# A change to a kernel

A Trainium2 kernel in raw Bass. Each change is traced through the code before it is run; then its result is given, and at the end why.

## The inputs

From the reference program:

~~~python
D_MODEL = 1024
BATCH = 1
SEQ = 256
DEPTH = 1
EPS = 1e-5
NEG_INF = -1e30
A_HEADS = 8
A_HEAD_DIM = 64
A_WIDTH = A_HEADS * A_HEAD_DIM
A_PATTERNS = ((128, 1), (512, 4), (2048, 16))
A_QBLOCK = 64
B_HEADS = 8
B_NOPE = 64
B_ROPE = 32
B_V = 64
B_WIDTH = B_HEADS * B_V
Q_LORA = 256
KV_LORA = 128
ROPE_THETA = 10000.0
B_QBLOCK = 128
OFF_QA = 0
OFF_KA = OFF_QA + A_WIDTH
OFF_VA = OFF_KA + A_WIDTH
OFF_CQ = OFF_VA + A_WIDTH
OFF_CKV = OFF_CQ + Q_LORA
OFF_KR = OFF_CKV + KV_LORA
OFF_GA = OFF_KR + B_ROPE
OFF_GB = OFF_GA + D_MODEL
IN_COLS = OFF_GB + D_MODEL
N_EXPERTS = 32
TOP_K = 4
D_EXPERT = D_MODEL
SWIGLU_LIMIT = 7.0
SWIGLU_ALPHA = 1.702
MOE_BLOCK = 256
kernel_name = "hybrid_dilated_mla_moe_encoder"
_drawn_inputs = setup_inputs
def setup_inputs(seed: int = 0) -> dict:
    key = jax.random.key(seed)
    ks = jax.random.split(key, 20)
    n = jax.random.normal
    f = jnp.float32
    return {
        "x": n(ks[0], (BATCH, SEQ, D_MODEL), f),
        "norm1_g": 1.0 + 0.02 * n(ks[1], (DEPTH, D_MODEL), f),
        "w_in": n(ks[2], (DEPTH, D_MODEL, IN_COLS), f) * D_MODEL ** -0.5,
        "q_a_norm_g": 1.0 + 0.02 * n(ks[3], (DEPTH, Q_LORA), f),
        "kv_a_norm_g": 1.0 + 0.02 * n(ks[4], (DEPTH, KV_LORA), f),
        "w_uq": n(ks[5], (DEPTH, Q_LORA, B_HEADS, B_NOPE + B_ROPE), f) * Q_LORA ** -0.5,
        "w_uk": n(ks[6], (DEPTH, KV_LORA, B_HEADS, B_NOPE), f) * KV_LORA ** -0.5,
        "w_uv": n(ks[7], (DEPTH, KV_LORA, B_HEADS, B_V), f) * KV_LORA ** -0.5,
        "w_a_out": n(ks[8], (DEPTH, A_WIDTH, D_MODEL), f) * A_WIDTH ** -0.5,
        "w_b_out": n(ks[9], (DEPTH, B_WIDTH, D_MODEL), f) * B_WIDTH ** -0.5,
        "w_o": n(ks[10], (DEPTH, D_MODEL, D_MODEL), f) * D_MODEL ** -0.5,
        "norm2_g": 1.0 + 0.02 * n(ks[11], (DEPTH, D_MODEL), f),
        "w_router": n(ks[12], (DEPTH, D_MODEL, N_EXPERTS), f) * D_MODEL ** -0.5,
        "b_router": 0.01 * n(ks[13], (DEPTH, N_EXPERTS), f),
        "w_gate_up": n(ks[14], (DEPTH, N_EXPERTS, D_MODEL, 2 * D_EXPERT), f) * D_MODEL ** -0.5,
        "b_gate_up": 0.02 * n(ks[15], (DEPTH, N_EXPERTS, 2 * D_EXPERT), f),
        "w_down": n(ks[16], (DEPTH, N_EXPERTS, D_EXPERT, D_MODEL), f) * D_EXPERT ** -0.5,
        "b_down": 0.02 * n(ks[17], (DEPTH, N_EXPERTS, D_MODEL), f),
        "final_g": 1.0 + 0.02 * n(ks[18], (D_MODEL,), f),
    }
def setup_inputs(seed=0):
    import zlib
    import numpy as np
    out = dict(_drawn_inputs(seed))
    spreads = {}
    factors = {'q_a_norm_g': 8.0,
     'kv_a_norm_g': 5.21,
     'b_gate_up': 5.153,
     'b_down': 24.136,
     'final_g': 24.584,
     'norm2_g': 3.252,
     'b_router': 4.075}
    for name, (base, spread) in spreads.items():
        noise = np.random.default_rng([zlib.crc32(name.encode()), seed]).standard_normal(out[name].shape)
        drawn = base * np.exp(spread * noise) if base else spread * noise
        out[name] = __import__('jax').numpy.asarray(drawn.astype(out[name].dtype))
    for name, factor in factors.items():
        out[name] = (out[name] * factor).astype(out[name].dtype)
    return out
~~~

## The kernel

This version passes the check below. Parts that the changes do not touch are left out, as marked.

~~~python
import math
from contextlib import ExitStack
import numpy as np
import concourse.bass as bass
from concourse import mybir
F32 = mybir.dt.float32
I32 = mybir.dt.int32
ALU = mybir.AluOpType
ACT = mybir.ActivationFunctionType
AX_X = mybir.AxisListType.X
P = 128
D = 1024
SEQ = 256
TT = SEQ // P
KT = D // P
# ... lines 16 to 18 left out
AW = HEADS * HD
NOPE, ROPE = 64, 32
# ... lines 21 to 23 left out
OFF_LATENT = 3 * AW
OFF_GATES = OFF_LATENT + LATENT
SCALE_A = HD ** -0.5
SCALE_B = QK_B ** -0.5
# ... lines 28 to 30 left out
E = 32
TOP = 4
F = D
LIMIT, ALPHA = 7.0, 1.702
CAP = 64
ROUNDS = SEQ // CAP
BANK = 512
SLOT = 2048
RING = 24
LATE = 16
FRONT = [("latent", 2), ("qk", 4), ("v", 2), ("uq", 1), ("uk", 1), ("uv", 1), ("gates", 8), ("out", 4), ("wo", 4)]
FIRST = {}
for _name, _n in FRONT:
    FIRST[_name] = sum(n for _, n in FRONT[:len(FIRST)])
N_FRONT = sum(n for _, n in FRONT)
UP_SLOTS = KT
DOWN_SLOTS = KT // 2
PER_EXPERT = UP_SLOTS + DOWN_SLOTS
PAIR = RING // PER_EXPERT
SPAN = 4
TURNS = E // PAIR
UNROLL = 2 * PAIR
def constants():
# ... lines 54 to 60 left out
    slot = np.arange(CAP)
    slots = np.tile(slot, (P, 1))
    before = (p[:, None] < p[None, :]).astype(np.float32)
    ones = np.ones((P, P))
# ... lines 65 to 69 left out
    parts = {"ident": ident, "slots": slots, "fold": fold, "cos": rope_cos, "sin": rope_sin, "before": before,
             "ones": ones, "dist": dist, "log_count": log_count}
    at, place = 0, {}
    for name, a in parts.items():
        place[name] = (at, a.shape[1])
        at += a.shape[1]
    return np.concatenate([a.astype(np.float32) for a in parts.values()], 1), place
def rows_of(w, per):
    k, n = w.shape[0] // P, w.shape[1]
    return w.reshape(k // per, per, P, n).transpose(0, 2, 1, 3).reshape(k // per, P, per * n)
def pack_front(w_in, w_uq, w_uk, w_uv, w_a_out, w_b_out, w_o):
    slots = list(rows_of(w_in[:, OFF_LATENT:OFF_GATES], 4)) + list(rows_of(w_in[:, 0:2 * AW], 2))
    slots += list(rows_of(w_in[:, 2 * AW:3 * AW], 4))
    slots += list(rows_of(w_uq.reshape(Q_RANK, -1), 2)) + [w_uk.reshape(KV_RANK, -1), w_uv.reshape(KV_RANK, -1)]
    for g in range(8):
        slots += list(rows_of(w_in[:, OFF_GATES + g * 2 * P:OFF_GATES + (g + 1) * 2 * P], KT))
# ... lines 86 to 92 stand in the diff
    return packed
def pack_experts(w_gate_up, w_down):
    ups = w_gate_up.reshape(E, KT // SPAN, SPAN, P, 2 * F).transpose(0, 1, 3, 2, 4).reshape(-1, P, SPAN * SLOT)
    downs = w_down.reshape(E, KT, P, D).transpose(0, 2, 1, 3).reshape(-1, P, SPAN * SLOT)
    return np.ascontiguousarray(ups), np.ascontiguousarray(downs)
def build(nc, x, norm1_g, q_a_norm_g, kv_a_norm_g, norm2_g, w_router, b_router, b_gate_up, b_down, final_g,
          front_slots, up_units, down_units, table, out):
    place = constants()[1]
    table_width = sum(n for _, n in place.values())
    fixed_width, front_width = place["cos"][0], place["dist"][0]
    with ExitStack() as ctx:
# ... lines 104 to 115 left out
        sums = sb("sums", [P, 16])
# ... lines 117 to 119 left out
        places = sb("places", [P, TT, ROUNDS * E])
# ... lines 121 to 135 left out
        scrap = held(0, TT, D)
        xrow = view("x", 0, TT, D)
# ... lines 138 to 149 left out
        gateT = view("g", 0, 2 * KT, SEQ)
        x2T = view("g", 2048, KT, SEQ)
# ... lines 152 to 166 left out
        pick = held(5120, TT, 2 * CAP)
# ... lines 168 to 173 left out
        router_w = held(3456, KT, E)
        router_b = held(3712, E)
        part_rows = held(3744, TT, P)
        logits, struck = (held(4096 + n * TT * (E + TOP), TT, E + TOP) for n in range(2))
        best, strike = (held(4240 + n * TT * 8, TT, 8) for n in range(2))
        chosen, expo = (held(4272 + n * TT * E, TT, E) for n in range(2))
# ... lines 180 to 187 left out
        slots, before, ones, fold = (cst(n) for n in ("slots", "before", "ones", "fold"))
        ps = ctx.enter_context(nc.psum_tensor("ps", [P, 8, BANK], F32))
        GATE, UP, Y, MIX = 4, 5, 6, 7
# ... lines 191 to 194 left out
        opened = sem("sums_opened")
        loaded = [sem(f"slot_loaded{s}") for s in range(RING)]
        grouped = [sem(f"group_loaded{g}") for g in range(RING // SPAN)]
        freed = sem("ring_freed")
        squares, power, ms = sem("squares"), sem("power"), sem("mean_squares")
# ... lines 200 to 208 left out
        s_done, max_ready, dve_step = sem("scores_done"), sem("max_ready"), sem("dve_step")
# ... lines 210 to 214 left out
        wo_done = sem("wo_done")
        x2_ready, x2_sq, h2_ready = sem("x2_ready"), sem("x2_squares"), sem("h2_ready")
        x2T_ps, x2T_v, x2T_a = sem("x2T_ps"), sem("x2T_vector"), sem("x2T_scalar")
        router_ready = sem("router_ready")
        part_done, part_ready, logit_done, top_ready, expo_ready = sem("part_done"), sem("part_ready"), sem("logit_done"), sem("top_ready"), sem("expo_ready")
        chosen_ready, rout_ready, count_done = sem("chosen_ready"), sem("rout_ready"), sem("count_done")
        first_gates, first_ps, down_bias_in = sem("first_gates"), sem("first_ps"), sem("down_bias_loaded")
        over_ready, moe_zero = sem("over_ready"), sem("moe_zero")
        pick_ready, gated_ready, gathered, gathered_low, xT_ready, xT_high = (sem(n) for n in ("pick_ready", "gated_ready", "gathered", "gathered_low", "xT_ready", "xT_high"))
        gT_done, gT_ready, up_done, clamped, sig_ready = (sem(n) for n in ("gatedT_done", "gatedT_ready", "up_done", "clamped", "sig_ready"))
        act_ready, actT_done, actT_ready, y_ready = (sem(n) for n in ("act_ready", "actT_done", "actT_ready", "y_ready"))
# ... lines 226 to 238 left out
        def slot(n, *shape):
            return shaped(ring[:, n % LATE, 0:int(np.prod(shape))], *shape)
        def front_loads(at):
            return len(range(at, N_FRONT, LATE)) if at < LATE else 0
        def through(name):
            return FIRST[name] + dict(FRONT)[name]
        def homes(pair, high):
            if pair % 2:
                return xT[:, 2:4] if high else xT[:, 0:2]
            return xT[:, 1:4:2] if high else xT[:, 0:3:2]
# ... lines 249 to 252 left out
        def _(sp):
# ... lines 254 to 259 left out
            for t in range(TT):
                sp.dma_start(xrow[:, t:t + 1, :], x_rows[:, t:t + 1, :]).then_inc(s_x[t], 16)
            with nc.allow_non_contiguous_dma(reason="norm weights as columns, 1k words"):
                sp.dma_start(g1[:, :], norm1_g[0].rearrange("(k p) -> p k", p=P)).then_inc(s_g1, 16)
            for n, (dst, src) in enumerate(front):
                if n >= LATE:
                    sp.wait_ge(freed, n - LATE + 1)
                sp.dma_start(dst, src).then_inc(loaded[n % LATE], 16)
# ... lines 268 to 272 left out
            def expert_load(i, at):
                g, part = divmod(at, SPAN)
                sp.dma_start(ring[:, at:at + 1, :], unit(i, g)[:, :, part * SLOT:(part + 1) * SLOT]).then_inc(loaded[at], 16)
            def after_front(ats):
                for at in ats:
                    sp.wait_ge(freed, max(range(at, N_FRONT, LATE)) + 1)
                    expert_load(0, at)
            after_front(range(11, 16))
            after_front(range(0, 2))
            sp.wait_ge(s_done, 2 * HEADS)
            for at in (16, 17):
                expert_load(0, at)
            after_front(range(2, 3))
            sp.wait_ge(pv_done, HEADS)
            for at in (18, 19):
                expert_load(0, at)
            after_front(range(3, 7))
            sp.wait_ge(ab_done, KT)
            expert_load(0, 20)
            after_front(range(7, 11))
# ... lines 293 to 307 stand in the diff
                    group_load(i, g)
            for at in range(RING):
                fine_load(TURNS - 1, at)
            sp.wait_ge(freed, N_FRONT + (TURNS - 1) * RING + PER_EXPERT + 1)
            sp.dma_start(gf, final_g.rearrange("(a d) -> a d", a=1).to_broadcast([P, D])).then_inc(s_gf, 16)
            sp.wait_ge(freed, N_FRONT + E * PER_EXPERT)
            sp.wait_ge(over_ready, 1)
            any_over = sp.value_load(over[0:1, ROUNDS * E:ROUNDS * E + 1])
            with sp.If(any_over > 0):
                done = sp.alloc_register("over_done_sp")
                sp.reg_mov(done, 0)
                with sp.Fori(1, ROUNDS) as r:
                    with sp.Fori(0, E) as e:
                        need = sp.value_load(over[0:1, bass.ds(r * E + e, 1)])
                        with sp.If(need > 0):
# ... lines 323 to 325 left out
                            sp.wait_ge(scattered, k + 1)
                            for j in range(UP_SLOTS // SPAN):
                                sp.dma_start(ring[:, SPAN * j:SPAN * (j + 1), :], up_rows[:, bass.ds(row + j, 1), :]).then_inc(v_loaded, 16)
                            for j in range(DOWN_SLOTS // SPAN):
                                at = UP_SLOTS + SPAN * j
                                sp.dma_start(ring[:, at:at + SPAN, :], down_rows[:, bass.ds(low + j, 1), :]).then_inc(v_loaded, 16)
# ... lines 332 to 335 left out
        def _(pool):
            pool.memset(eps[:, :], -0.5).then_inc(zeroed, 1)
            pool.wait_ge(zeroed, 1)
            for t in range(TT):
                pool.wait_ge(ms, t + 1)
                pool.tensor_tensor(sums[:, 2 + t:3 + t], sums[:, 2 + t:3 + t], eps[:, 0:1], ALU.pow).then_inc(power, 1)
# ... lines 342 to 344 left out
            pool.tensor_tensor(sums[:, 8:12], sums[:, 8:12], eps[:, 0:4], ALU.pow).then_inc(power, 1)
            steps = 0
            def turn(rows, a, b, heads):
                nonlocal steps
                half = ROPE // 2
# ... lines 350 to 353 left out
                pool.tensor_tensor(a, rows, c, ALU.mult).then_inc(pool_step, 1)
                pool.tensor_tensor(b, rows, s, ALU.mult).then_inc(pool_step, 1)
# ... lines 356 to 369 left out
            for k in range(HEADS):
                if k >= 2:
                    pool.wait_ge(max_ready, k - 1)
                pool.tensor_scalar(bias_a[:, k % 2, :], dist, -2.0 ** (-8.0 * (k + 1) / HEADS), None, ALU.mult).then_inc(pool_step, 1)
                steps += 1
                pool.wait_ge(pool_step, steps)
                pool.tensor_tensor(bias_a[:, k % 2, :], bias_a[:, k % 2, :], log_count, ALU.add).then_inc(biased, 1)
# ... lines 377 to 383 left out
            for n in range(2 * TT):
                t = n % TT
                pool.wait_ge(ms, 4 + n)
                pool.tensor_tensor(sums[:, 2 + t:3 + t], sums[:, 2 + t:3 + t], eps[:, 0:1], ALU.pow).then_inc(power, 1)
# ... lines 388 to 390 left out
        def _(act):
            act.dma_start(ident, table[:, 0:P]).then_inc(s_ident, 16)
            for t in range(TT):
                act.wait_ge(s_x[t], 16)
                act.activation(scrap[:, t, 0:BANK], xrow[:, t, 0:BANK], ACT.Square, scale=D ** -0.5,
                               accum_out=sums[:, 12 + 2 * t:13 + 2 * t]).then_inc(squares, 1)
            act.wait_ge(s_g1, 16)
            act.wait_ge(squares, TT)
            for j in (2, 3):
                act.wait_ge(hT_ps, j + 1)
                for k in range(2):
                    last = act.activation(hT[:, 2 * j + k, :], ps[:, j, k * SEQ:(k + 1) * SEQ], ACT.Copy,
                                          scale=g1[:, 2 * j + k:2 * j + k + 1])
# ... lines 404 to 411 left out
            act.dma_start(router_w, w_router[0].rearrange("(k p) e -> p k e", p=P)).then_inc(s_mid, 16)
            act.dma_start(router_b, b_router[0:1, :].to_broadcast([P, E])).then_inc(s_mid, 16)
            for t in range(TT):
                act.wait_ge(freed, through("latent"))
                act.activation(cn[:, t, 0:Q_RANK], ps[:, 4 + t, 0:Q_RANK], ACT.Square, accum_out=sums[:, 4 + t:5 + t])
                act.activation(cn[:, t, Q_RANK:], ps[:, 4 + t, Q_RANK:Q_RANK + KV_RANK], ACT.Square,
                               accum_out=sums[:, 6 + t:7 + t]).then_inc(lat_sq, 1)
            act.wait_ge(freed, through("qk"))
# ... lines 420 to 423 left out
            def exps(k):
                act.wait_ge(max_ready, k + 1)
                for t in range(TT):
                    src, scale = (probs[:, k % 2, t, :], 1.0) if k < HEADS else (ps[:, k % 2, t * SEQ:(t + 1) * SEQ], SCALE_B)
                    last = act.activation(probs[:, k % 2, t, :], src, ACT.Exp, bias=soft[:, k % 2, t:t + 1], scale=scale,
                                          accum_out=soft[:, k % 2, 2 + t:3 + t])
# ... lines 430 to 435 left out
            act.wait_ge(freed, through("v"))
# ... lines 437 to 439 left out
            for p in range(HEADS // 2):
# ... lines 441 to 445 left out
                if p < 2:
                    act.wait_ge(*((uq_half, 1), (freed, through("uq")))[p])
                    act.activation(qb[:, p, 0:5 * QK_B], ps[:, 6, 0:5 * QK_B], ACT.Copy)
                    act.activation(qb[:, p, 5 * QK_B:], ps[:, 7, 0:3 * QK_B], ACT.Copy).then_inc(qb_ready, 1)
                else:
                    act.wait_ge(freed, through(("uk", "uv")[p - 2]))
# ... lines 452 to 462 left out
            act.dma_start(xrow[:, :, :], x_rows).then_inc(s_xagain, 16)
            exps(HEADS)
            exps(HEADS + 1)
            for k in range(HEADS, 2 * HEADS):
                take_probsT(k)
                if k + 2 < 2 * HEADS:
                    exps(k + 2)
            for q in range(4):
                act.dma_start(up_bias[q * E:(q + 1) * E, :], b_gate_up[0][:, q * BANK:(q + 1) * BANK]).then_inc(s_bias, 16)
            act.dma_start(g2, norm2_g[0:1, :].to_broadcast([P, D])).then_inc(s_bias, 16)
            act.wait_ge(cleared, 2)
            for n in range(2):
                act.dma_start(y_e[n * CAP:n * CAP + E, :], b_down[0][:, n * BANK:(n + 1) * BANK]).then_inc(down_bias_in, 16)
# ... lines 476 to 488 stand in the diff
                act.wait_ge(top_ready, t + 1)
                last = act.activation(expo[:, t, :], logits[:, t, 0:E], ACT.Exp, bias=sums[:, 12 + t:13 + t])
            last.then_inc(expo_ready, 1)
            act.activation(warm[:, 1:2], eps[:, 0:1], ACT.Sigmoid)
            def take_gatedT(b, bank=MIX):
                return act.activation(gatedT[:, b].rearrange("p a b -> p (a b)"), ps[:, bank, 0:TT * P], ACT.Copy)
            def take_xT(pair, high, bank=UP):
# ... lines 496 to 504 stand in the diff
                    act.wait_ge(gT_done, e + 1)
                    take_gatedT(u % 2).then_inc(gT_ready, 1)
                    act.wait_ge(clamped, e + 1)
                    act.activation(sig, gate_c, ACT.Sigmoid, scale=ALPHA).then_inc(sig_ready, 1)
                    if not (isinstance(i, int) and e >= E - PAIR):
                        act.wait_ge(gathered, e + 2)
                        take_xT(u // PAIR + 1, u % PAIR).then_inc(xT_ready, 1)
                    act.wait_ge(freed, i * (UNROLL * PER_EXPERT) + (N_FRONT + (u + 1) * PER_EXPERT))
                    act.activation(y_e, ps[:, Y, :], ACT.Copy).then_inc(y_ready, 1)
            with act.Fori(0, E // UNROLL - 1) as i:
                experts(i)
            experts(E // UNROLL - 1)
            act.wait_ge(over_ready, 1)
            any_over = act.value_load(over[0:1, ROUNDS * E:ROUNDS * E + 1])
            with act.If(any_over > 0):
                done = act.alloc_register("over_done_act")
                act.reg_mov(done, 0)
                with act.Fori(1, ROUNDS) as r:
                    with act.Fori(0, E) as e:
                        need = act.value_load(over[0:1, bass.ds(r * E + e, 1)])
                        with act.If(need > 0):
                            k = act.snap(done)
                            act.wait_ge(v_gathered, k + 1)
                            act.activation(xT_over, ps[:, MIX, :].rearrange("p (k s) -> p k s", k=KT), ACT.Copy).then_inc(v_xT, 1)
                            act.wait_ge(v_gTd, k + 1)
                            take_gatedT(0).then_inc(v_gT, 1)
                            act.wait_ge(v_cl, k + 1)
                            act.activation(sig, gate_c, ACT.Sigmoid, scale=ALPHA).then_inc(v_sig, 1)
                            act.wait_ge(v_yd, k + 1)
                            act.activation(y_e, ps[:, Y, :], ACT.Copy).then_inc(v_y, 1)
# ... lines 535 to 538 left out
            for t in range(TT):
                for n in range(2):
                    act.wait_ge(*((first_banks, 1), (first_banks, 2), (first_banks, 3), (scattered, 1))[2 * t + n])
                    act.activation(h2[:, t, n * BANK:(n + 1) * BANK], ps[:, 2 * t + n, :], ACT.Square, scale=D ** -0.5,
                                   accum_out=sums[:, 4 + 2 * t + n:5 + 2 * t + n]).then_inc(fin_sq, 1)
            for m in range(2 * TT):
                t, a = m // 2, m % 2 * BANK
                act.wait_ge(fin_ready, m + 1)
                act.dma_start(out_rows[:, t:t + 1, a:a + BANK], final[:, t:t + 1, a:a + BANK]).then_inc(s_out, 16)
            act.wait_ge(s_out, 16 * 2 * TT)
        @block.vector
        def _(dve):
            step = [0]
            def step_wait():
                dve.wait_ge(dve_step, step[0])
            def stepped(ins):
                ins.then_inc(dve_step, 1)
                step[0] += 1
            for t in range(TT):
# ... lines 558 to 560 left out
                step_wait()
                dve.wait_ge(squares, t + 1)
                dve.scalar_tensor_tensor(out=sums[:, 2 + t:3 + t], in0=sums[:, 12 + 2 * t:13 + 2 * t], scalar=EPS,
                                         in1=sums[:, 13 + 2 * t:14 + 2 * t], op0=ALU.add, op1=ALU.add).then_inc(ms, 1)
                dve.wait_ge(power, t + 1)
                dve.tensor_scalar(xs[:, t, :], xrow[:, t, :], sums[:, 2 + t:3 + t], None, ALU.mult).then_inc(xs_ready, 1)
            dve.wait_ge(s_g1, 16)
            for j in (0, 1):
                dve.wait_ge(hT_ps, j + 1)
                dve.tensor_tensor(hT[:, 2 * j:2 * j + 2, :], ps[:, j, :].rearrange("p (a b) -> p a b", a=2),
                                  g1[:, 2 * j:2 * j + 2].unsqueeze(2).to_broadcast([P, 2, SEQ]), ALU.mult).then_inc(hT_v, 1)
            dve.wait_ge(lat_sq, TT)
            stepped(dve.tensor_scalar(sums[:, 8:10], sums[:, 4:6], 1.0 / Q_RANK, EPS, ALU.mult, ALU.add))
            dve.tensor_scalar(sums[:, 10:12], sums[:, 6:8], 1.0 / KV_RANK, EPS, ALU.mult, ALU.add).then_inc(ms, 1)
# ... lines 575 to 577 left out
            dve.wait_ge(power, 3)
# ... lines 579 to 582 left out
            dve.wait_ge(freed, through("qk"))
# ... lines 584 to 593 left out
            dve.tensor_scalar(cT[:, 2, :], ps[:, 5, 0:SEQ], gkv[:, 0:1], None, ALU.mult).then_inc(cT_ready, 1)
            def maxes(k):
                dve.wait_ge(s_done, k + 1)
                b = k % 2
                if k < HEADS:
                    dve.wait_ge(biased, k + 1)
                    for t in range(TT):
                        at = P * (TT - 1 - t)
# ... lines 602 to 605 left out
                step_wait()
                dve.tensor_scalar(soft[:, b, 0:2], soft[:, b, 6:8], -1.0 if k < HEADS else -SCALE_B, None, ALU.mult).then_inc(max_ready, 1)
            def norms(k):
# ... lines 609 to 611 left out
                step_wait()
# ... lines 613 to 618 left out
            def take_gates(g):
                dve.wait_ge(freed, FIRST["gates"] + g + 1)
                dve.tensor_copy(gateT[:, 2 * g:2 * g + 2, :], ps[:, 6 + g % 2, :].rearrange("p (a b) -> p a b", a=2)).then_inc(gz_ready, 1)
# ... lines 622 to 639 left out
            dve.tensor_tensor(router_w, router_w, g2_col[:, :].unsqueeze(2).to_broadcast([P, KT, E]), ALU.mult).then_inc(router_ready, 1)
# ... lines 641 to 648 left out
            take_o(7)
            for d in range(KT):
                dve.wait_ge(ab_done, d + 1)
                dve.wait_ge(gates_on, d % 4 + 1)
                stepped(dve.tensor_tensor(gateT[:, d:d + KT + 1:KT, :], gateT[:, d:d + KT + 1:KT, :],
                                          ps[:, d % 4, :].rearrange("p (a b) -> p a b", a=2), ALU.mult))
                step_wait()
                dve.tensor_tensor(gateT[:, d, :], gateT[:, d, :], gateT[:, KT + d, :], ALU.add).then_inc(merged, 1)
            dve.wait_ge(s_const, 32)
            dve.wait_ge(s_xagain, 16)
            dve.wait_ge(s_bias, 16 * 5)
# ... lines 660 to 677 stand in the diff
                                                 in1=router_b[:, :], op0=ALU.mult, op1=ALU.add))
                step_wait()
                stepped(dve.max(best[:, t, :], logits[:, t, 0:E]))
                step_wait()
                stepped(dve.tensor_copy(strike[:, t, 0:TOP], best[:, t, 0:TOP]))
                dve.tensor_scalar(sums[:, 12 + t:13 + t], best[:, t, 0:1], -1.0, None, ALU.mult).then_inc(top_ready, 1)
                step_wait()
                stepped(dve.match_replace(struck[:, t, :], strike[:, t, :], logits[:, t, :], -BIG))
                step_wait()
                dve.tensor_scalar(chosen[:, t, :], struck[:, t, 0:E], -BIG, None, ALU.is_equal).then_inc(chosen_ready, 1)
            def normed(t, n):
# ... lines 689 to 716 stand in the diff
                return last
            def build_gated(b, e, je):
                for t in range(TT):
                    dve.tensor_scalar(gated[:, b, t, :].rearrange("p (n s) -> p n s", n=2), slots.unsqueeze(1).to_broadcast([P, 2, CAP]), places[:, t, bass.ds(je, 1)], routing[:, t, bass.ds(e, 1)],
                                      ALU.is_equal, ALU.mult)
                return dve.tensor_copy(expert_row[:, b, :], fold[:, bass.ds(e, 1)].to_broadcast([P, CAP]))
            def clamp_gate():
# ... lines 724 to 734 stand in the diff
                stepped(dve.tensor_scalar(over[0:1, r * E:(r + 1) * E], counts[0:1, TT * E:(TT + 1) * E], float(CAP * r), None, ALU.is_gt))
            stepped(dve.tensor_reduce(sums[0:1, 14:15], counts[0:1, TT * E:(TT + 1) * E], AX_X, ALU.max))
# ... lines 737 to 743 stand in the diff
            stepped(dve.tensor_reduce(sums[:, 4:6], expo[:, :, :], AX_X, ALU.add))
            step_wait()
            stepped(dve.reciprocal(sums[:, 6:8], sums[:, 4:6]))
            step_wait()
            for t in range(TT):
                last = dve.tensor_scalar(routing[:, t, 0:E], expo[:, t, :], sums[:, 6 + t:7 + t], None, ALU.mult)
            last.then_inc(rout_ready, 1)
            dve.wait_ge(rout_ready, 1)
            dve.wait_ge(moe_zero, 4)
            for n in range(2):
                a = n * CAP
# ... lines 755 to 757 left out
            dve.wait_ge(first_ps, 1)
            build_gated(1, 1, 1).then_inc(gated_ready, 1)
            with dve.Fori(0, E // UNROLL) as i:
                for u in range(UNROLL):
                    e = i * UNROLL + u
                    if u % PAIR == 0:
                        dve.wait_ge(gathered, e + 1)
                        build_picks(0, e + PAIR)
                        build_picks(1, e + PAIR + 1).then_inc(pick_ready, 1)
                    dve.wait_ge(up_done, e + 1)
                    clamp_up().then_inc(clamped2, 1)
                    dve.wait_ge(freed, i * (UNROLL * PER_EXPERT) + (N_FRONT + u * PER_EXPERT + UP_SLOTS))
# ... lines 770 to 772 left out
                    dve.scalar_tensor_tensor(out=up_c, in0=up_c, scalar=1.0, in1=gate_c, op0=ALU.add, op1=ALU.mult).then_inc(raised, 1)
                    dve.wait_ge(raised, e + 1)
                    dve.wait_ge(sig_ready, e + 1)
                    dve.tensor_tensor(act_v, up_c, sig, ALU.mult).then_inc(act_ready, 1)
                    dve.wait_ge(actT_done, e + 1)
                    dve.tensor_copy(actT, ps[:, MIX, :]).then_inc(actT_ready, 1)
# ... lines 779 to 781 left out
            with dve.If(any_over > 0):
# ... lines 783 to 785 left out
                with dve.Fori(1, ROUNDS) as r:
                    with dve.Fori(0, E) as e:
                        need = dve.value_load(over[0:1, bass.ds(r * E + e, 1)])
                        with dve.If(need > 0):
# ... lines 790 to 798 left out
                            dve.scalar_tensor_tensor(out=up_c, in0=up_c, scalar=1.0, in1=gate_c, op0=ALU.add, op1=ALU.mult).then_inc(v_raised, 1)
                            dve.wait_ge(v_raised, k + 1)
                            dve.wait_ge(v_sig, k + 1)
                            dve.tensor_tensor(act_v, up_c, sig, ALU.mult).then_inc(v_act, 1)
                            dve.wait_ge(v_aTd, k + 1)
                            dve.tensor_copy(actT, ps[:, MIX, :]).then_inc(v_aT, 1)
# ... lines 805 to 808 left out
            def last_norm(t, n):
                dve.wait_ge(power, 6 + t)
                dve.scalar_tensor_tensor(out=final[:, t, n * BANK:(n + 1) * BANK], in0=ps[:, 2 * t + n, :], scalar=sums[:, 2 + t:3 + t],
                                         in1=gf[:, n * BANK:(n + 1) * BANK], op0=ALU.mult, op1=ALU.mult).then_inc(fin_ready, 1)
# ... lines 813 to 822 left out
        def _(pe):
            def arrived(n):
                pe.wait_ge(loaded[n % LATE], 16 * (n // LATE + 1))
# ... lines 826 to 885 left out
            for k in range(KT):
# ... lines 887 to 896 left out
                if k % 4 == 3:
                    last.then_inc(freed, 1)
            def latent_part(n):
# ... lines 900 to 902 left out
                if n < 2:
# ... lines 904 to 907 left out
                    last.then_inc((uq_half, freed)[n], 1)
# ... lines 909 to 911 left out
                last.then_inc(freed, 1)
# ... lines 913 to 935 left out
            def gates(g):
# ... lines 937 to 944 left out
                last.then_inc(freed, 1)
# ... lines 946 to 971 left out
            mix_out(3, 0).then_inc(freed, 1)
            pe.wait_ge(o_ready, HEADS)
            arrived(FIRST["out"] + 1)
            for d in range(4):
                mix_out(d, 1).then_inc(ab_done, 1)
            arrived(FIRST["out"] + 2)
            arrived(FIRST["out"] + 3)
            for d in range(4, KT):
                pe.wait_ge(merged, d - 3)
                last = mix_out(d, 0)
                if d in (4, 7):
# ... lines 983 to 989 stand in the diff
                last.then_inc(x2T_ps, 1)
            def route(t, j):
# ... lines 992 to 998 stand in the diff
                pe.wait_ge(part_ready, t + 1)
                pe.matmul(ps[:, 5, t * E:(t + 1) * E], part_rows[:, t, :], fold[:, 0:E], start=True, stop=True).then_inc(logit_done, 1)
# ... lines 1001 to 1063 stand in the diff
                return last
            def gather_over():
                for k in range(KT):
                    for t in range(TT):
                        last = pe.matmul(ps[:, MIX, k * CAP:(k + 1) * CAP], h2[:, t, k * P:(k + 1) * P], pick[:, t, 0:CAP], start=t == 0, stop=t == TT - 1)
                return last
            def turn(rows, bank=MIX):
                for c in range(4):
                    last = pe.transpose(ps[:, bank, c * P:(c + 1) * P], rows[:, c * P:(c + 1) * P], ident)
                return last
            def turn_gated(b, bank=MIX):
                for t in range(TT):
                    last = pe.transpose(ps[:, bank, t * P:(t + 1) * P], gated[:, b, t, :], ident)
                return last
# ... lines 1078 to 1090 left out
            def up_biases(b):
                for bank, n in ((GATE, 0), (UP, 1), (GATE, 1), (UP, 0)):
                    rows = slice(E * (2 * (bank - GATE) + n), E * (2 * (bank - GATE) + n + 1))
                    pe.matmul(ps[n * CAP:(n + 1) * CAP, bank, :], expert_row[rows, b, :], up_bias[rows, :], start=False, stop=False,
                              skip_group_check=True)
            def down_tile(k, w):
                for n in range(2):
                    last = pe.matmul(ps[n * CAP:(n + 1) * CAP, Y, :], lhs(actT, k), w[:, n * BANK:(n + 1) * BANK],
                                     start=k == 0, stop=k == KT - 1, skip_group_check=True)
                return last
            def scatter(b, n):
                t, half = divmod(n, 2)
# ... lines 1103 to 1110 stand in the diff
            def experts(i):
                static = isinstance(i, int)
                for u in range(UNROLL):
                    e = i * UNROLL + u
                    b = u % 2
                    pair = u // PAIR
                    def use(j):
                        at = u % PAIR * PER_EXPERT + j
                        turn = i * (UNROLL // PAIR) + pair
                        if static and fine(turn, at):
                            pe.wait_ge(loaded[at], 16 * (front_loads(at) + sum(fine(n, at) for n in range(turn + 1))))
                        elif at % SPAN == 0:
                            pe.wait_ge(grouped[at // SPAN], i * (16 * UNROLL // PAIR) + 16 * (pair - 1))
                        return halves(at)
                    for k in range(KT):
# ... lines 1126 to 1134 stand in the diff
                                pe.wait_ge(y_ready, 1)
                            turn_gated(b).then_inc(gT_done, 1)
                        if k == 6:
                            up_biases(b)
                    following = not (static and e >= E - PAIR)
                    pe.wait_ge(y_ready, e + 1)
                    for n in range(2 * TT):
# ... lines 1142 to 1148 stand in the diff
                    pe.wait_ge(act_ready, e + 1)
                    turn(act_v).then_inc(actT_done, 1)
                    if following:
                        for k in range(4 * b + 1, 4 * b + 4):
                            last = gather(k)
                        last.then_inc(gathered, 1)
                    pe.wait_ge(actT_ready, e + 1)
                    for j in range(DOWN_SLOTS):
                        w = use(UP_SLOTS + j)
                        down_tile(2 * j, w[0])
                        down_tile(2 * j + 1, w[1]).then_inc(freed, 1)
                    if following:
                        pe.wait_ge(xT_ready, e + 2)
# ... lines 1162 to 1165 left out
            pe.wait_ge(y_ready, E + 1)
# ... lines 1167 to 1170 left out
            with pe.If(any_over > 0):
                done = pe.alloc_register("over_done_pe")
                pe.reg_mov(done, 0)
                with pe.Fori(1, ROUNDS) as r:
                    with pe.Fori(0, E) as e:
                        need = pe.value_load(over[0:1, bass.ds(r * E + e, 1)])
                        with pe.If(need > 0):
# ... lines 1178 to 1181 left out
                            turn_gated(0).then_inc(v_gTd, 1)
# ... lines 1183 to 1220 left out
~~~

## The check

Each version is built for the chip and then run in the instruction-level simulator with its race detector on. The run must end, and the outputs must be finite and agree with the reference within bounds. A version can fail by a data race, a semaphore race, a deadlock, NaN or inf, wrong values, a read of memory that it has not written, or a refusal by the build. The simulator fills memory that was never written with NaN and refuses most reads of bytes that still belong to an earlier tile.

## Change 1, to the kernel above

~~~diff
--- before.py
+++ after.py
@@ -86,7 +86,8 @@
     for half in range(2):
         for w in (w_a_out, w_b_out):
             slots += list(rows_of(w[:, half * BANK:(half + 1) * BANK], 4))
-    slots += list(rows_of(w_o, 2))
+    for half in range(2):
+        slots += list(rows_of(w_o[:, half * BANK:(half + 1) * BANK], 4))
     packed = np.zeros((len(slots), P, SLOT), np.float32)
     for n, a in enumerate(slots):
         packed[n, :, :a.shape[1]] = a
@@ -293,15 +294,17 @@
             expert_load(0, 21)
             sp.wait_ge(part_done, TT)
             expert_load(0, 22)
-            sp.wait_ge(opened, 1)
-            expert_load(0, 23)
             def group_load(i, g):
                 sp.wait_ge(freed, i * RING + (N_FRONT - RING + SPAN * (g + 1)))
                 sp.dma_start(ring[:, SPAN * g:SPAN * (g + 1), :], unit(i, g)).then_inc(grouped[g], 16)
             def fine_load(i, at):
                 sp.wait_ge(freed, i * RING + (N_FRONT - RING + at + 1))
                 expert_load(i, at)
-            for at in range(RING):
+            for at in range(4):
+                fine_load(1, at)
+            sp.wait_ge(opened, 1)
+            expert_load(0, 23)
+            for at in range(4, RING):
                 fine_load(1, at)
             with sp.Fori(2, TURNS - 1) as i:
                 for g in range(RING // SPAN):
@@ -476,13 +479,19 @@
             for n in range(4):
                 act.wait_ge(gz_ready, 8)
                 act.activation(gateT[:, n:2 * KT:4, :], gateT[:, n:2 * KT:4, :], ACT.Sigmoid).then_inc(gates_on, 1)
-            for t in range(TT):
-                for n in range(2):
-                    act.wait_ge(x2_ready, 2 * t + n + 1)
-                    act.activation(scrap[:, t, n * BANK:(n + 1) * BANK], xrow[:, t, n * BANK:(n + 1) * BANK], ACT.Square, scale=D ** -0.5,
-                                   accum_out=sums[:, 4 + 2 * t + n:5 + 2 * t + n]).then_inc(x2_sq, 1)
-                act.wait_ge(x2T_ps, 2 * t + 2)
+            def x2_square(t, n):
+                act.wait_ge(x2_ready, 2 * n + t + 1)
+                act.activation(scrap[:, t, n * BANK:(n + 1) * BANK], xrow[:, t, n * BANK:(n + 1) * BANK], ACT.Square, scale=D ** -0.5,
+                               accum_out=sums[:, 4 + 2 * t + n:5 + 2 * t + n]).then_inc(x2_sq, 1)
+            def take_x2T(t):
+                act.wait_ge(x2T_ps, 3 + t)
                 act.activation(x2T[:, 4:8, t * P:(t + 1) * P], ps[:, 2 * t + 1, :].rearrange("p (a b) -> p a b", a=4), ACT.Copy).then_inc(x2T_a, 1)
+            x2_square(0, 0)
+            x2_square(1, 0)
+            x2_square(0, 1)
+            take_x2T(0)
+            x2_square(1, 1)
+            take_x2T(1)
             act.wait_ge(zeroed, 1)
             act.activation(warm[:, 0:1], eps[:, 0:1], ACT.Exp)
             for t in range(TT):
@@ -496,9 +505,9 @@
                 return act.activation(homes(pair, high).rearrange("p u k s -> p k u s"),
                                       ps[:, bank, :].rearrange("p (k u s) -> p k u s", k=4, u=2), ACT.Copy)
             act.wait_ge(gathered_low, 1)
-            take_xT(0, 0, MIX).then_inc(xT_ready, 1)
+            take_xT(0, 0, Y).then_inc(xT_ready, 1)
             act.wait_ge(first_ps, 1)
-            take_gatedT(1).then_inc(y_ready, 1)
+            take_gatedT(1, Y).then_inc(y_ready, 1)
             def experts(i):
                 for u in range(UNROLL):
                     e = i * UNROLL + u
@@ -660,18 +669,18 @@
             dve.wait_ge(moe_zero, 3)
             counts = ps[:, GATE, P:P + (TT + 1) * E]
             def residual(t, n):
-                dve.wait_ge(*((wo_done, 1), (wo_done, 1), (wo_done, 2), (freed, through("wo")))[2 * t + n])
+                dve.wait_ge(*((wo_done, 1), (freed, FIRST["wo"] + 2), (wo_done, 2), (freed, through("wo")))[2 * n + t])
                 dve.tensor_tensor(xrow[:, t, n * BANK:(n + 1) * BANK], xrow[:, t, n * BANK:(n + 1) * BANK], ps[:, 4 + 2 * t + n, :],
                                   ALU.add).then_inc(x2_ready, 1)
             def take_x2T(t):
-                dve.wait_ge(x2T_ps, 2 * t + 1)
+                dve.wait_ge(x2T_ps, t + 1)
                 dve.tensor_copy(x2T[:, 0:4, t * P:(t + 1) * P], ps[:, 2 * t, :].rearrange("p (a b) -> p a b", a=4)).then_inc(x2T_v, 1)
             def mean_square(t):
                 return dve.scalar_tensor_tensor(out=sums[:, 2 + t:3 + t], in0=sums[:, 4 + 2 * t:5 + 2 * t], scalar=EPS,
                                                 in1=sums[:, 5 + 2 * t:6 + 2 * t], op0=ALU.add, op1=ALU.add)
             def choose(t):
                 dve.wait_ge(part_done, t + 1)
-                dve.tensor_copy(part_rows[:, t, :], ps[:, 4, 0:P]).then_inc(part_ready, 1)
+                dve.tensor_copy(part_rows[:, t, :], ps[:, (4, 0)[t], 0:P]).then_inc(part_ready, 1)
                 dve.wait_ge(power, 4 + t)
                 dve.wait_ge(logit_done, t + 1)
                 stepped(dve.scalar_tensor_tensor(out=logits[:, t, 0:E], in0=ps[:, 5, t * E:(t + 1) * E], scalar=sums[:, 2 + t:3 + t],
@@ -689,28 +698,38 @@
                 a = n * BANK
                 dve.scalar_tensor_tensor(out=h2[:, t, a:a + BANK], in0=xrow[:, t, a:a + BANK], scalar=sums[:, 2 + t:3 + t], in1=g2[:, a:a + BANK],
                                          op0=ALU.mult, op1=ALU.mult).then_inc(h2_ready, 1)
+            def build_places(r):
+                return dve.tensor_scalar(places[:, :, r * E:(r + 1) * E], struck[:, :, 0:E], -float(1 + CAP * r), None, ALU.add)
+            def first_picks(t):
+                dve.wait_ge(chosen_ready, t + 1)
+                dve.wait_ge(count_done, t + 1)
+                stepped(dve.scalar_tensor_tensor(out=struck[:, t, 0:E], in0=counts[:, t * E:(t + 1) * E], scalar=1.0, in1=chosen[:, t, :],
+                                                 op0=ALU.add, op1=ALU.mult))
+                step_wait()
+                stepped(dve.tensor_scalar(places[:, t, 0:E], struck[:, t, 0:E], -1.0, None, ALU.add))
+                step_wait()
+                for b in range(PAIR):
+                    last = dve.tensor_scalar(pick[:, t, b * CAP:(b + 1) * CAP], slots, places[:, t, b:b + 1], None, ALU.is_equal)
+                last.then_inc(pick_ready, 1)
             residual(0, 0)
+            take_x2T(0)
+            residual(1, 0)
+            take_x2T(1)
             residual(0, 1)
-            take_x2T(0)
-            dve.wait_ge(x2_sq, 2)
+            dve.wait_ge(x2_sq, 3)
             mean_square(0).then_inc(ms, 1)
+            dve.wait_ge(power, 4)
+            normed(0, 0)
+            normed(0, 1)
             choose(0)
-            residual(1, 0)
-            normed(0, 0)
-            take_x2T(1)
-            normed(0, 1)
             residual(1, 1)
+            first_picks(0)
             dve.wait_ge(x2_sq, 4)
             mean_square(1).then_inc(ms, 1)
             choose(1)
             normed(1, 0)
-            dve.wait_ge(chosen_ready, TT)
-            dve.wait_ge(count_done, 1)
-            stepped(dve.scalar_tensor_tensor(out=struck[:, :, 0:E], in0=counts[:, 0:TT * E].rearrange("p (t e) -> p t e", t=TT),
-                                             scalar=1.0, in1=chosen[:, :, :], op0=ALU.add, op1=ALU.mult))
-            step_wait()
-            def build_places(r):
-                return dve.tensor_scalar(places[:, :, r * E:(r + 1) * E], struck[:, :, 0:E], -float(1 + CAP * r), None, ALU.add)
+            first_picks(1)
+            normed(1, 1)
             def build_picks(b, je):
                 for t in range(TT):
                     last = dve.tensor_scalar(pick[:, t, b * CAP:(b + 1) * CAP], slots, places[:, t, bass.ds(je, 1)], None, ALU.is_equal)
@@ -724,11 +743,6 @@
                 return dve.tensor_scalar(gate_c, ps[:, GATE, :], LIMIT, None, ALU.min)
             def clamp_up():
                 return dve.tensor_scalar(up_c, ps[:, UP, :], LIMIT, -LIMIT, ALU.min, ALU.max)
-            stepped(build_places(0))
-            step_wait()
-            build_picks(0, 0)
-            build_picks(1, 1).then_inc(pick_ready, 1)
-            normed(1, 1)
             for r in range(1, ROUNDS):
                 stepped(build_places(r))
             for r in range(ROUNDS):
@@ -737,7 +751,7 @@
             step_wait()
             dve.tensor_scalar(over[0:1, ROUNDS * E:ROUNDS * E + 1], sums[0:1, 14:15], float(CAP), None, ALU.is_gt).then_inc(over_ready, 1)
             dve.wait_ge(gathered, 1)
-            dve.tensor_copy(homes(0, 1).rearrange("p u k s -> p k u s"), ps[:, Y, :].rearrange("p (k u s) -> p k u s", k=4, u=2)).then_inc(xT_high, 1)
+            dve.tensor_copy(homes(0, 1).rearrange("p u k s -> p k u s"), ps[:, MIX, :].rearrange("p (k u s) -> p k u s", k=4, u=2)).then_inc(xT_high, 1)
             dve.wait_ge(expo_ready, 1)
             stepped(dve.tensor_tensor(expo[:, :, :], expo[:, :, :], chosen[:, :, :], ALU.mult))
             step_wait()
@@ -983,7 +997,7 @@
                     last.then_inc(freed, 1)
                 mix_out(d, 1).then_inc(ab_done, 1)
             def turn_rows(t, j):
-                pe.wait_ge(x2_ready, 2 * t + j + 1)
+                pe.wait_ge(x2_ready, 2 * j + t + 1)
                 for k in range(4):
                     a = (4 * j + k) * P
                     last = pe.transpose(ps[:, 2 * t + j, k * P:(k + 1) * P], xrow[:, t, a:a + P], ident)
@@ -992,7 +1006,7 @@
                 pe.wait_ge((x2T_v, x2T_a)[j], t + 1)
                 for q in range(4):
                     k = 4 * j + q
-                    last = pe.matmul(ps[q * E:(q + 1) * E, 4, 0:P], router_w[:, k, :], x2T[:, k, t * P:(t + 1) * P], start=j == 0, stop=j == 1)
+                    last = pe.matmul(ps[q * E:(q + 1) * E, (4, 0)[t], 0:P], router_w[:, k, :], x2T[:, k, t * P:(t + 1) * P], start=j == 0, stop=j == 1)
                 if j == 1:
                     last.then_inc(part_done, 1)
             def add_parts(t):
@@ -1001,63 +1015,62 @@
             def open_sums(t, n):
                 return pe.matmul(ps[:, 2 * t + n, :], ident, xrow[:, t, n * BANK:(n + 1) * BANK], start=True, stop=False, skip_group_check=True)
             def project(t, k, n):
-                w = slot(FIRST["wo"] + k // 2, 2, D)
-                return pe.matmul(ps[:, 4 + 2 * t + n, :], gateT[:, k, t * P:(t + 1) * P], w[:, k % 2, n * BANK:(n + 1) * BANK],
+                w = slot(FIRST["wo"] + 2 * n + k // 4, 4, BANK)
+                return pe.matmul(ps[:, 4 + 2 * t + n, :], gateT[:, k, t * P:(t + 1) * P], w[:, k % 4, :],
                                  start=k == 0, stop=k == KT - 1)
+            counts = ps[:, GATE, P:P + (TT + 1) * E]
             for k in range(KT):
-                if k % 2 == 0:
-                    arrived(FIRST["wo"] + k // 2)
+                if k % 4 == 0:
+                    arrived(FIRST["wo"] + k // 4)
                 pe.wait_ge(merged, k + 1)
-                for n in range(2):
-                    last = project(0, k, n)
+                last = project(0, k, 0)
                 if k == 0:
                     last.then_inc(freed, 1)
             last.then_inc(wo_done, 1)
+            for k in range(KT):
+                last = project(1, k, 0)
+                if k % 4 == 3:
+                    last.then_inc(freed, 1)
+                if k == 3:
+                    turn_rows(0, 0)
             pe.wait_ge(router_ready, 1)
             pe.wait_ge(s_const, 32)
             for k in range(KT):
-                last = project(1, k, 0)
+                if k % 4 == 0:
+                    arrived(FIRST["wo"] + 2 + k // 4)
+                last = project(0, k, 1)
                 if k == 3:
-                    turn_rows(0, 0)
-                    turn_rows(0, 1)
+                    turn_rows(1, 0)
                 if k == 5:
                     route(0, 0)
-                    route(0, 1)
             last.then_inc(wo_done, 1)
-            add_parts(0)
             for k in range(KT):
                 last = project(1, k, 1)
-                if k % 2:
+                if k % 4 == 3:
                     last.then_inc(freed, 1)
-                if k == 3:
-                    turn_rows(1, 0)
-            open_sums(0, 0)
-            turn_rows(1, 1)
-            route(1, 0)
-            route(1, 1)
-            counts = ps[:, GATE, P:P + (TT + 1) * E]
+                if k == 2:
+                    turn_rows(0, 1)
+                if k == 4:
+                    route(0, 1)
+                if k == 5:
+                    route(1, 0)
+                if k == 6:
+                    add_parts(0)
             pe.wait_ge(chosen_ready, 1)
-            add_parts(1)
-            pe.matmul(counts[:, 0:E], before, chosen[:, 0, :], start=True, stop=True, skip_group_check=True)
+            pe.matmul(counts[:, 0:E], before, chosen[:, 0, :], start=True, stop=True, skip_group_check=True).then_inc(count_done, 1)
             pe.matmul(counts[:, 2 * E:3 * E], ones, chosen[:, 0, :], start=True, stop=False, skip_group_check=True)
             pe.matmul(counts[:, E:2 * E], ones, chosen[:, 0, :], start=False, stop=False, skip_group_check=True)
-            open_sums(0, 1)
-            pe.wait_ge(chosen_ready, 2)
-            pe.matmul(counts[:, E:2 * E], before, chosen[:, 1, :], start=False, stop=True, skip_group_check=True)
-            pe.matmul(counts[:, 2 * E:3 * E], ones, chosen[:, 1, :], start=False, stop=True, skip_group_check=True).then_inc(count_done, 1)
-            open_sums(1, 0)
+            turn_rows(1, 1)
+            route(1, 1)
             def picked(bank, q, k, t, first, last):
                 return pe.matmul(ps[:, bank, q * 2 * CAP:(q + 1) * 2 * CAP], h2[:, t, k * P:(k + 1) * P], pick[:, t, :], start=first, stop=last,
                                  skip_group_check=True)
-            def gather_first():
-                for t in range(TT):
-                    for k in range(KT):
-                        if k % 4 == 0:
-                            pe.wait_ge(h2_ready, 2 * t + k // 4 + 1)
-                        last = picked((MIX, Y)[k // 4], k % 4, k, t, t == 0 and k % 4 == 0, t == TT - 1)
-                        if t == TT - 1 and k == 3:
-                            last.then_inc(gathered_low, 1)
-                last.then_inc(gathered, 1)
+            def gather_first(t, ks):
+                for k in ks:
+                    if k % 4 == 0:
+                        pe.wait_ge(h2_ready, 2 * t + k // 4 + 1)
+                    last = picked((Y, MIX)[k // 4], k % 4, k, t, t == 0 and k % 4 == 0, t == TT - 1)
+                return last
             def gather(k):
                 for t in range(TT):
                     last = picked(UP, k % 4, k, t, t == 0, t == TT - 1)
@@ -1103,8 +1116,16 @@
                 rows = slice(half * CAP, (half + 1) * CAP)
                 return pe.matmul(ps[:, n, :], gatedT[rows, b, t, :], y_e[rows, :], start=False, stop=False, skip_group_check=True)
             pe.wait_ge(pick_ready, 1)
-            gather_first()
-            open_sums(1, 1).then_inc(opened, 1)
+            gather_first(0, range(0, 2))
+            add_parts(1)
+            gather_first(0, range(2, 8))
+            pe.wait_ge(chosen_ready, 2)
+            pe.matmul(counts[:, E:2 * E], before, chosen[:, 1, :], start=False, stop=True, skip_group_check=True)
+            pe.matmul(counts[:, 2 * E:3 * E], ones, chosen[:, 1, :], start=False, stop=True, skip_group_check=True).then_inc(count_done, 1)
+            open_sums(0, 0)
+            pe.wait_ge(pick_ready, 2)
+            gather_first(1, range(0, 4)).then_inc(gathered_low, 1)
+            gather_first(1, range(4, 8)).then_inc(gathered, 1)
             pe.wait_ge(over_ready, 1)
             pe.wait_ge(down_bias_in, 32)
             pe.wait_ge(xT_ready, 1)
@@ -1126,9 +1147,13 @@
                         if static and e == 0 and k == 4:
                             pe.wait_ge(xT_high, 1)
                         up_tile(homes(pair, k // 4)[:, b, k % 4, :], k, use(k), up_done).then_inc(freed, 1)
-                        if static and e == 0 and k == 1:
+                        if static and e == 0 and k in (0, 1, 2):
+                            last = open_sums(*((0, 1), (1, 0), (1, 1))[k])
+                            if k == 2:
+                                last.then_inc(opened, 1)
+                        if static and e == 0 and k == 3:
                             pe.wait_ge(first_gates, 1)
-                            turn_gated(1).then_inc(first_ps, 1)
+                            turn_gated(1, Y).then_inc(first_ps, 1)
                         if k == 5:
                             pe.wait_ge(gated_ready, e + 1)
                             if static and e == 0:
@@ -1142,7 +1167,7 @@
                         scatter(1 - b, n)
                     if following:
                         if b == 0:
-                            pe.wait_ge(pick_ready, i * (UNROLL // PAIR) + (pair + 2))
+                            pe.wait_ge(pick_ready, i * (UNROLL // PAIR) + (pair + 3))
                         pe.wait_ge(clamped2, e + 1)
                         gather(4 * b)
                     pe.wait_ge(gT_ready, e + 1)
~~~

### Trace

1. The hunks in order.
- `pack_front`: `w_o` is cut by column half, 4 row blocks per slot.
- sp: `expert_load(0, 23)` moves behind `fine_load(1, 0..3)`.
- act: squares and x2T evacuations are reordered, with new counts on `x2_ready` and `x2T_ps`.
- act: the first `take_xT` and `take_gatedT` read bank Y.
- dve: `residual` and `take_x2T` get new waits; in `choose` part rows for t=1 come from bank 0.
- dve: `first_picks(t)` replaces the joint placement; `xT_high` comes from MIX.
- pe: project, turn, route, counts, gather and `open_sums` are reordered; `count_done` and the initial `pick_ready` now reach 2.

2. w_o slots. `rows_of(w_o half, 4)` gives 4*512 = 2048 words per slot. `project` reads slot `FIRST["wo"] + 2 * n + k // 4` as (4, BANK) with row `k % 4`, which matches. FIRST["wo"] = 23 and N_FRONT = 27. `freed` reaches 23 at project(0,0,0), 24 and 25 at project(1,3,0) and project(1,7,0), then 26 and 27 in project(1,·,1). Each increment follows that slot's last reader, so the layout and the releases agree.

3. Residuals. Index 2n+t gives (0,0) `wo_done` 1 on bank 4, (1,0) `freed` 25 on bank 6, (0,1) `wo_done` 2 on bank 5, and (1,1) `freed` 27 on bank 7. Each wait names the end of its own bank's group. The order on dve is (0,0), (1,0), (0,1), (1,1), which is 2n+t+1 in act and 2j+t+1 in `turn_rows`. Counts agree.

4. x2T. The PE turns (0,0), (1,0), (0,1), (1,1), so `x2T_ps` runs 1 to 4. Vector waits t+1 on banks 0 and 2; act waits 3+t on banks 1 and 3. `scrap` at `x2_sq` 3 has both t=0 halves done, so `normed(0, ·)` would be safe even if h2 shared that region; t=1 waits for 4.

5. Could the new order deadlock? turn_rows(0,1) at k=2 needs x2_ready 3, from `wo_done` 2, already issued. route(0,1) at k=4 needs `x2T_a` 1, and act reaches it after three squares. add_parts(0) at k=6 needs `part_ready` 1, issued in choose(0) after power 4. chosen_ready 1 follows; residual(1,1) has `freed` 27. first_picks(0) needs `count_done` 1, sent before turn_rows(1,1). choose(1) needs route(1,1), then add_parts(1), which sits after only pick_ready 1 and h2_ready 1. `count_done` 2 precedes PE's wait for pick_ready 2. h2_ready 4 comes from normed(1,1) after first_picks(1). No cycle appears.

6. sp queue: fine_load(1, at) waits freed 28+at, so at=3 needs 31, expert 0's up tile k=3. `opened` is sent after k=2. Slot 23 belongs to expert 1's down weights (12..23), so expert 0 does not wait on it. xrow's last reader on dve, `normed(1, 1)`, is ordered before `opened` through h2_ready 4, and act's squares before it through `x2_sq` 4. Closed.

7. Part rows. route(0,·) writes bank 4 after residual(0,0); route(1,·) writes bank 0 after take_x2T(0), ordered by `x2T_v`. Between route(1,0) and route(1,1) no start touches bank 0. open_sums(0,0) comes after chosen_ready 2, hence after the bank 0 copy. The three later opens use banks 1 to 3, whose readers were awaited by the routes.

8. First gather. Y holds k 0..3 and MIX k 4..7; starts occur only at t=0 with k%4==0. The interposed matmuls use banks 5, 4 and 0, so the accumulation bits survive. turn_gated(1, Y) follows xT_ready 1; MIX is rewritten after xT_high. `pick_ready` starts at 2 and the loop waits i*2+pair+3; dve's pair increments reach exactly that.

9. Counts. The accumulating columns: `counts[:, 0:E]` start, `2E:3E` start, `E:2E` without start onto cleared bits, then t=1 adds. No start hits bank 4 in between, so the values hold.

10. When may dve read them? PE issues
`pe.matmul(counts[:, 0:E], ... ).then_inc(count_done, 1)`
and then at once two more matmuls into `counts[:, 2 * E:3 * E]` and `counts[:, E:2 * E]`. All three lie in bank GATE (4): columns 128..159, 192..223 and 160..191, on all 128 partitions. dve does `dve.wait_ge(count_done, t + 1)` with t=0 and reads `counts[:, 0:E]`, also bank 4, all quadrants. Does another edge order the second and third matmuls before that read? `chosen_ready` 1 was dve's own increment. residual(1,1) waits `freed` 27, issued before the counts. The first PE wait after the trio is x2_ready 4, a dve-to-PE edge. So nothing does. The old code put its only `count_done` on the last counts matmul.

11. Weight of step 10. The columns differ, so no value is stale. The Trainium skill's PSUM page says a TensorE write and a VectorE read in the same bank and quadrant collide whether the columns match or not, and that guarding must be by bank. The residual(1,1) read of 512 columns probably delays dve past the two small matmuls, but that is timing, not an order. For t=1, `count_done` 2 is on the last matmul and the next PE write is to bank 0, so that read is clean.

12. Bank 5 in add_parts(1): choose(0)'s logits read precedes chosen_ready 1, which PE awaited. Bank 4 up tiles follow over_ready. These close.

13. Layout, counts, deadlock and accumulation all close. What remains is the bank 4 overlap: two PE writes that no semaphore orders against first_picks(0)'s read. It is a bank conflict rather than a byte overlap, so a check by bytes or by actual times could let it through. The forecast is a race on PSUM bank 4, with a pass the main alternative.

Verdict before the run: it fails with a data race (chance of passing: 42 in 100).

### Result

The version failed with a data race.

~~~text
PsumBankConflict: PSUM bank conflict (core 0): DVE READ(ps) and the earlier PE WRITE(ps) both use PSUM bank 4, partitions 0-31, and nothing orders them: the earlier instruction is PE instruction #542 and engine DVE is only synchronized with PE instructions through #540.
Prior Instruction I-2130 :  PE Matmult out=[dt.float32@ps_set+2208:[[4096, 128], [1, 32]]] in=[dt.float32@work_set+4272:[[7040, 128], [1, 32]], dt.float32@work_set+3328:[[7040, 128], [1, 128]]] start_tensor_calc=False stop_tensor_calc=False tile_size=(128, 128) tile_position=(0, 0) 
Current Instruction I-1100 : DVE TensorScalarPtr wait:S[count_done]>=1 out=[dt.float32@work_set+4168:[[7040, 128], [1, 32]]] in=[dt.float32@ps_set+2176:[[4096, 128], [1, 32]], 1, dt.float32@work_set+4272:[[7040, 128], [1, 32]]] op0=AluOpType.add reverse0=False op1=AluOpType.mult reverse1=False apply_transpose=False is_tensor_scalar_addr=False is_scalar_tensor_tensor=True is_tensor_tensor_scan=False negate_second_output=False  update:S[dve_step]++1
  Fil
~~~

## Trying a fix

Step 10 found it. PE #540, through which DVE is synchronized, is the `counts[:, 0:E]` matmul carrying `count_done`; #542, writing at 2208, is `counts[:, E:2 * E]`, 32 columns past the read at 2176. The increment belongs on that third matmul.

~~~diff
--- before.py
+++ after.py
@@ -1058,7 +1058,7 @@
                     add_parts(0)
             pe.wait_ge(chosen_ready, 1)
-            pe.matmul(counts[:, 0:E], before, chosen[:, 0, :], start=True, stop=True, skip_group_check=True).then_inc(count_done, 1)
+            pe.matmul(counts[:, 0:E], before, chosen[:, 0, :], start=True, stop=True, skip_group_check=True)
             pe.matmul(counts[:, 2 * E:3 * E], ones, chosen[:, 0, :], start=True, stop=False, skip_group_check=True)
-            pe.matmul(counts[:, E:2 * E], ones, chosen[:, 0, :], start=False, stop=False, skip_group_check=True)
+            pe.matmul(counts[:, E:2 * E], ones, chosen[:, 0, :], start=False, stop=False, skip_group_check=True).then_inc(count_done, 1)
             turn_rows(1, 1)
             route(1, 1)
~~~

`first_picks(0)` now waits for all three bank 4 matmuls. The next PE writes there follow `pick_ready` 1, after DVE's read, so both sides are ordered. `count_done` still reaches 2, and no PE wait stands inside the trio, so no count or cycle changes. The accumulation flags stay as they were. The remaining risk is a second fault in the moved gathers, `w_o` slots or left-out overlays, which this early stop could have hidden. Chance of passing: 82 in 100.

The patched version passed the check.

The pass confirms that ordering `first_picks(0)` after all three bank 4 matmuls removes the reported conflict, and that no second fault showed in the moved gathers or `w_o` slots; the patched version was not run on a chip. The patch cures the fault. It gives up only the chance for DVE's read to start before the two `ones` matmuls end; the rest of change 1 stays. No other printed place needs the same mend.

## Why change 1 failed

The deciding rule comes from the message and the Trainium skill's PSUM page: a TensorE write and a VectorE read in one bank and quadrant must be ordered, whichever columns they touch. Before change 1 the `count_done` increment stood on the last counts matmul, which kept DVE's read behind all of them. A chip is exposed too: the page reports `PSUM_COLLISION` and mostly wrong read data when such accesses overlap.

The trace in hindsight. The forecast was right. Step 10 decided it: it found no other edge before DVE's read. Step 6 has one false figure: "expert 1's down weights (12..23)". Expert 1 holds slots 12 to 23, of which 12 to 19 are up and 20 to 23 down; slot 23 is still a down slot, so its conclusion stands. Step 6 also links slot 23 to xrow, whose `view` placement is left out. Step 11's "probably delays dve" is a guess about timing. Step 13's doubt whether the check would let a conflict without shared bytes through is settled: it reports one by missing order on the bank. Steps 5, 8 and 9 agree with the patched version passing.

To carry over. When a semaphore increment is moved earlier within a run of matmuls, list every later matmul of that run that writes the bank its waiter touches, by bank and quadrant rather than by column, and check that some edge still orders each of them with the waiter's access.
